# Adaptive-norm transformer block with two gated feed-forwards and two attention branches

A Trainium2 kernel in Tile, and a series of changes to it. Each change is traced through the code, then its result is given.

The kernel keeps 512 tokens of width 1024 in `x`, and most matmul operands as a rounded high part and a remainder, so that `mm3` adds three products into one PSUM bank. `first_units` builds the first modulation and feed-forward columns in a fixed order; `layer` then runs the rest of the first feed-forward, `mix` with its two attention branches, the second feed-forward and the final norm. In `down` each token's sum of squares becomes `rstd`, and `norm_token` queues a `turn_token`, which transposes that token and writes its columns of `hH` and `hL` for the next stage. Most weights arrive on the sync queue through the `raw`, `wh` and `wl` rings, while `ada_vector` generators advance beside the matmuls. Tile places every semaphore and gives out slots tag by tag, and `manual_schedule` holds PE to code order.

## The inputs

The reference program's inputs, by name, type and shape:

~~~text
x: float32 [1, 512, 1024]
c: float32 [1, 1024]
positions: int32 [1, 512]
w_ada: float32 [1, 1024, 9216]
b_ada: float32 [1, 9216]
ffn1_norm: float32 [1, 1024]
ffn1_w_in: float32 [1, 1024, 5632]
ffn1_w_out: float32 [1, 2816, 1024]
mix_norm: float32 [1, 1024]
w_in: float32 [1, 1024, 4000]
mla_q_norm: float32 [1, 256]
mla_w_uq: float32 [1, 256, 768]
mla_kv_norm: float32 [1, 128]
mla_w_ukv: float32 [1, 128, 1024]
rel_bias: float32 [1, 513, 8]
w_branch_a: float32 [1, 512, 1024]
w_branch_b: float32 [1, 512, 1024]
w_out: float32 [1, 1024, 1024]
ffn2_norm: float32 [1, 1024]
ffn2_w_in: float32 [1, 1024, 5632]
ffn2_w_out: float32 [1, 2816, 1024]
final_norm: float32 [1024]
~~~

## The kernel

This version passes the check below.

~~~python
import math
from contextlib import ExitStack
import numpy as np
import concourse.bass as bass
import concourse.tile as tile
from concourse import mybir
from concourse.masks import make_identity
F32 = mybir.dt.float32
F32R = mybir.dt.float32r
I32 = mybir.dt.int32
AF = mybir.ActivationFunctionType
ALU = mybir.AluOpType
AX = mybir.AxisListType
PSUM = bass.MemoryType.PSUM
P = 128
S = 512
D = 1024
NT = S // P
KT = D // P
FF = 2816
NF = FF // P
F0 = 3
HEADS = 8
NOPE, ROPE = 64, 32
QD = NOPE + ROPE
HROPE = ROPE // 2
LAT = 256 + 128 + 32
EPS = 1e-6
BIG = 1e30
MLA_SCALE = QD ** -0.5
CA_SCALE = 64 ** -0.5
COL_FFN1, COL_MIX, COL_FFN2, COL_Q, COL_KV, COL_C = 0, 8, 16, 24, 26, 27
COL_B = 35
EARLY = 2
LAG_DOWN, LAG_OUT = 2, 0
EARLY_UP, FLUSH_UP = 3, (0, 2)
FLUSH_LAT = {0: 2, 1: 1}
GA = 5
MLA_PLAN = "f2 t0 f2 t1 s0 s1 f1 v0 s2 f1 t2 v1 f2 s3 t3 f1 v2 f1 v3"
TURN_PLAN = "f2 t0 f2 t1 s0 s1 f2 v0 s2 f2 t2 v1 f2 s3 t3 f2 v2 f2 v3"
CA_PLAN = "f2 t0 f2 t1 s0 s1 f2 s2 f2 v0 t2 f2 v1 s3 t3 f2 v2 f1 v3"
END_PLAN = "f3 t0 f2 t1 s0 s1 f2 v0 s2 f2 t2 v1 f2 s3 t3 f2 v2 f0 v3"
NCOL = COL_B + 72
def split_bits(value, bits, parts):
    out = []
    for _ in range(parts - 1):
        _, e = math.frexp(value)
        q = 2.0 ** (e - bits)
        piece = math.floor(value / q) * q
        out.append(piece)
        value -= piece
    out.append(float(np.float32(value)))
    return out
class Head:
    def __init__(self, blk, h, scores, mask, v, out):
        self.blk, self.nc, self.h, self.scores_into, self.mask, self.out = blk, blk.nc, h, scores, mask, out
        self.probs = blk.sc4((P, 10 * P))
        self.st = blk.stat()
        self.v = v
        self.offs = [P * (qi * (qi + 1) // 2) for qi in range(NT)]
        self.pts = {}
    def scores(self, qi):
        nc = self.nc
        n, o = (qi + 1) * P, self.offs[qi]
        s = self.blk.bank("s")
        self.scores_into(s, qi, n)
        p = self.probs[:, o:o + n]
        low, tot, inv = (self.st[:, 4 * qi + i:4 * qi + i + 1] for i in range(3))
        nc.vector.tensor_tensor_reduce(
            p, s[:, :n], self.mask[:, (NT - 1 - qi) * P:], 1.0, 3.0e38, ALU.add, ALU.min, low)
        nc.scalar.activation(p, p, AF.Exp, scale=-1.0, bias=low, accum_out=tot)
        nc.vector.reciprocal(inv, tot)
        nc.vector.tensor_scalar(p, p, inv, None, op0=ALU.mult)
    def turn(self, kb):
        nc = self.nc
        n = (NT - kb) * P
        pt = self.blk.bank("t")
        for i, qi in enumerate(range(kb, NT)):
            o = self.offs[qi] + kb * P
            nc.tensor.transpose(pt[:, i * P:(i + 1) * P], self.probs[:, o:o + P], self.blk.ident)
        pair = self.blk.slot([P, 2, 512], F32R, "pt")
        ph, pl = pair[:, 0], pair[:, 1]
        nc.scalar.copy(ph[:, :n], pt[:, :n])
        nc.vector.tensor_tensor(pl[:, :n], pt[:, :n], ph[:, :n].bitcast(F32), op=ALU.subtract)
        self.pts[kb] = ph, pl
    def values(self, kb):
        mm = self.nc.tensor.matmul
        if kb == 0:
            self.vs = self.blk.v_parts(self.v, self.h)
            self.o = self.blk.bank("o")
        n = (NT - kb) * P
        for i, part in enumerate(self.pts[kb]):
            mm(self.o[:, kb * P:], self.vs[:, kb], part[:, :n], start=kb == 0 and i == 0, stop=kb == NT - 1 and i == 1)
    def finish(self):
        nc, blk, h = self.nc, self.blk, self.h
        o32, b = blk.o32[:, h // 2 % 2], (h % 2) * 64
        main, rest = slice(b, b + 64), slice(64 - b, 128 - b)
        nc.scalar.copy(o32[main], self.o[rest])
        nc.vector.tensor_tensor(o32[main], self.o[main], o32[main], op=ALU.add)
        if h % 2:
            self.out.append(blk.slot([P, 2, S], F32R, "o_hl"))
            blk.split(o32, self.out[-1][:, 0], self.out[-1][:, 1])
class Fill:
    def __init__(self, ahead):
        self.jobs, self.ready, self.run, self.ahead = [], [], None, ahead
    def add(self, prepare, run):
        self.jobs.append((prepare, run))
    def look(self, n):
        while self.jobs and len(self.ready) < n:
            prepare, run = self.jobs.pop(0)
            self.ready.append((run, prepare()))
    def __call__(self, n):
        while n > 0:
            if self.run is None:
                self.look(1)
                if not self.ready:
                    return
                run, units = self.ready.pop(0)
                self.run = run(units)
                self.look(self.ahead)
            try:
                next(self.run)
                n -= 1
            except StopIteration:
                self.run = None
    def drain(self):
        self(1 << 30)
class Block:
    def __init__(self, tc, io, ctx):
        self.tc, self.nc, self.io = tc, tc.nc, io
        nc = self.nc
        self.fix = ctx.enter_context(tc.tile_pool(name="fix", bufs=1))
        self.ring = ctx.enter_context(tc.tile_pool(name="ring", bufs=3))
        self.main = ctx.enter_context(tc.tile_pool(name="main", bufs=NF))
        self.ps = ctx.enter_context(tc.tile_pool(name="ps", bufs=2, space=PSUM))
        fix = self.fix
        self.x = fix.tile([P, NT, D], F32, tag="x16", name="x_sb")
        dram = ctx.enter_context(tc.tile_pool(name="dram", bufs=1, space=bass.MemoryType.DRAM))
        self.x_home = [dram.tile([P, D], F32, name=f"x_home{t}") for t in range(NT)]
        self.hH = fix.tile([P, KT, S], F32R, name="h_hi")
        self.hL = fix.tile([P, KT, S], F32R, name="h_lo")
        self.ident = fix.tile([P, P], F32, name="ident")
        self.ones = fix.tile([P, P], F32R, name="ones")
        self.cols = fix.tile([P, NCOL], F32, name="cols_sb")
        self.cact = fix.tile([P, KT], F32, name="cact")
        self.neghalf = fix.tile([P, 4], F32, name="neghalf")
        self.scale = [fix.tile([P, KT], F32, name=f"scale{i}") for i in range(3)]
        self.shift = [fix.tile([P, KT], F32, name=f"shift{i}") for i in range(3)]
        self.cos = fix.tile([P, NT, HROPE], F32, name="cos_sb")
        self.sin = fix.tile([P, NT, HROPE], F32, name="sin_sb")
        self.ss = fix.tile([P, NT, 2], F32, name="ss")
        self.rstd = fix.tile([P, NT], F32, name="rstd")
        make_identity(nc, self.ident)
        nc.gpsimd.memset(self.ones.bitcast(F32), 1.0)
        nc.gpsimd.memset(self.neghalf, -0.5)
    def bank(self, tag):
        return self.ps.tile([P, 512], F32, tag=tag, name="ps_" + tag, bufs={"mm": 3, "o": 1}.get(tag, 2))
    def slot(self, shape, dtype, name):
        return self.main.tile(list(shape), dtype, tag="slot", name=name, bufs=NF)
    def sc4(self, shape=(P, D), dtype=F32):
        return self.ring.tile(list(shape), dtype, tag="sc4", name="sc4")
    def raw(self, n, src):
        t = self.ring.tile([P, n], F32, tag="raw", name="raw", bufs=4)
        self.nc.sync.dma_start(t, src)
        return t
    def split(self, src, hi, lo, low_engine=None):
        nc = self.nc
        nc.scalar.copy(hi, src)
        (low_engine or nc.vector).tensor_tensor(lo, src, hi.bitcast(F32), op=ALU.subtract)
    def unit(self, n, src, low_engine=None, store=None):
        raw = self.raw(n, src)
        if store:
            hi, lo = (store([P, n], F32R, "w" + p) for p in "hl")
        else:
            hi = self.ring.tile([P, n], F32R, tag="wh", name="wh")
            lo = self.ring.tile([P, n], F32R, tag="wl", name="wl")
        self.split(raw, hi, lo, low_engine or self.low_engine)
        return hi, lo
    def mm3(self, ps, lhs, rhs, start, stop):
        (lh, ll), (rh, rl) = lhs, rhs
        mm = self.nc.tensor.matmul
        mm(ps, lh, rh, start=start, stop=False)
        mm(ps, lh, rl, start=False, stop=False)
        mm(ps, ll, rh, start=False, stop=stop)
    def rsqrt(self, out, mean):
        nc = self.nc
        n = mean.shape[-1]
        nc.gpsimd.tensor_tensor(out, mean, self.neghalf[:, :n], op=ALU.pow)
    def square_half(self, t, hf, junk):
        self.nc.scalar.activation(
            junk, self.x[:, t, hf * 512:(hf + 1) * 512], AF.Square,
            scale=1.0 / 32.0, accum_out=self.ss[:, t, hf:hf + 1])
    def token_rstd(self, t):
        nc = self.nc
        nc.vector.tensor_scalar(self.ss[:, t, 0:1], self.ss[:, t, 0:1], EPS, None, op0=ALU.add)
        nc.vector.tensor_tensor(self.ss[:, t, 0:1], self.ss[:, t, 0:1], self.ss[:, t, 1:2], op=ALU.add)
        self.rsqrt(self.rstd[:, t:t + 1], self.ss[:, t, 0:1])
    def norm_token(self, t, which, xn):
        nc = self.nc
        nc.vector.tensor_scalar(xn, self.x[:, t], self.rstd[:, t:t + 1], None, op0=ALU.mult)
        self.pending.append(lambda: self.turn_token(t, which, xn))
    def flush(self):
        if self.pending:
            self.pending.pop(0)()
    def turn_token(self, t, which, xn):
        nc = self.nc
        h32 = xn.rearrange("p (k c) -> p k c", k=KT)
        for g in range(2):
            pt = self.bank("t")
            for j in range(4):
                nc.tensor.transpose(pt[:, j * P:(j + 1) * P], xn[:, (4 * g + j) * P:(4 * g + j + 1) * P], self.ident)
            for j in range(4):
                k = 4 * g + j
                sc, sh = self.scale[which][:, k:k + 1], self.shift[which][:, k:k + 1]
                if j == 0:
                    nc.vector.tensor_scalar(h32[:, k], pt[:, j * P:(j + 1) * P], sc, sh, op0=ALU.mult, op1=ALU.add)
                else:
                    nc.scalar.activation(h32[:, k], pt[:, j * P:(j + 1) * P], AF.Identity, scale=sc, bias=sh)
        ts = slice(t * P, (t + 1) * P)
        self.split(h32, self.hH[:, :, ts], self.hL[:, :, ts])
    def ada_step(self, acc, j, w, first=False):
        if first:
            self.nc.vector.tensor_scalar(acc, w, self.cact[:, j:j + 1], None, op0=ALU.mult)
        else:
            self.nc.vector.scalar_tensor_tensor(acc, w, self.cact[:, j:j + 1], acc, op0=ALU.mult, op1=ALU.add)
    def ada_columns(self, acc, vec):
        nc = self.nc
        res = self.ring.tile([P, KT], F32, tag="adac", name="adac", bufs=2)
        for g in range(0, KT, 4):
            pt = self.bank("t")
            for j in range(4):
                nc.tensor.transpose(pt[:, j * P:(j + 1) * P], acc[:, (g + j) * P:(g + j + 1) * P], self.ident)
            nc.vector.tensor_reduce(res[:, g:g + 4], pt.rearrange("p (j c) -> p j c", j=4), axis=AX.X, op=ALU.add)
        b = COL_B + KT * vec
        nc.vector.tensor_tensor(res, res, self.cols[:, b:b + KT], op=ALU.add)
        return res
    def ada_rows(self, acc, out):
        nc = self.nc
        hi, lo = self.sc4(dtype=F32R), self.sc4(dtype=F32R)
        self.split(acc, hi, lo)
        for hf in range(2):
            cs = slice(hf * 512, (hf + 1) * 512)
            ps = self.bank("t")
            nc.tensor.matmul(ps, self.ones, hi[:, cs], start=True, stop=False)
            nc.tensor.matmul(ps, self.ones, lo[:, cs], start=False, stop=True)
            nc.scalar.mul(out[:, cs], ps, 0.5)
    def ada_vector(self, vec):
        io, nc = self.io, self.nc
        layer, kind = divmod(vec, 3)
        acc = self.main.tile([P, D], F32, tag="ada", name="ada_acc", bufs=1)
        if kind == 2:
            nc.gpsimd.memset(acc, 0.0)
            nc.scalar.dma_start(acc[0:1], io["b_ada"][:, vec * D:(vec + 1) * D])
        for j in range(KT):
            self.ada_step(acc, j, self.raw(D, io["w_ada"][j * P:(j + 1) * P, vec * D:(vec + 1) * D]), j == 0 and kind < 2)
            yield j == KT - 1
        if kind == 2:
            self.gate[layer] = self.fix.tile([P, D], F32, tag="gate", name="gate_bc", bufs=2)
            self.ada_rows(acc, self.gate[layer])
        else:
            res = self.ada_columns(acc, vec)
            if kind == 0:
                nc.vector.tensor_copy(self.shift[layer], res)
            else:
                col = (COL_FFN1, COL_MIX, COL_FFN2)[layer]
                nc.vector.scalar_tensor_tensor(
                    self.scale[layer], res, 1.0, self.cols[:, col:col + KT], op0=ALU.add, op1=ALU.mult)
        yield
    def vectors(self, vecs):
        for vec in vecs:
            yield from self.ada_vector(vec)
    @staticmethod
    def advance(gen, n):
        for _ in range(n):
            if next(gen, None):
                break
    def rope_angles(self):
        nc, io = self.nc, self.io
        n = NT * HROPE
        work = self.sc4((P, 4, n))
        pos_i = self.ring.tile([P, NT], I32, tag="posi", name="pos_i", bufs=1)
        freq, pos = work[:, 3, :HROPE], work[:, 3, HROPE:HROPE + NT]
        nc.scalar.dma_start(pos_i, io["pos"])
        nc.scalar.dma_start(freq, io["freq"])
        nc.vector.tensor_copy(pos, pos_i)
        ang, q, r = (work[:, i] for i in range(3))
        for t in range(NT):
            nc.vector.tensor_scalar(ang[:, t * HROPE:(t + 1) * HROPE], freq, pos[:, t:t + 1], None, op0=ALU.mult)
        magic = 1.5 * 2.0 ** 23
        nc.vector.tensor_scalar(q, ang, 1.0 / (2.0 * math.pi), magic, op0=ALU.mult, op1=ALU.add)
        nc.vector.tensor_scalar(q, q, magic, None, op0=ALU.subtract)
        big = magic * 2.0 ** 11
        nc.vector.tensor_scalar(r, q, big, big, op0=ALU.add, op1=ALU.subtract)
        nc.vector.tensor_tensor(q, q, r, op=ALU.subtract)
        for piece in split_bits(2.0 * math.pi, 12, 4):
            for part in (r, q):
                nc.vector.scalar_tensor_tensor(ang, part, -piece, ang, op0=ALU.mult, op1=ALU.add)
        lim = 3.1415925
        nc.vector.tensor_scalar(ang, ang, lim, -lim, op0=ALU.min, op1=ALU.max)
        sin = self.sin.rearrange("p t f -> p (t f)")
        cos = self.cos.rearrange("p t f -> p (t f)")
        nc.scalar.activation(sin, ang, AF.Sin)
        nc.scalar.activation(q, ang, AF.Sin, scale=0.5)
        nc.vector.tensor_tensor(q, q, q, op=ALU.mult)
        nc.vector.tensor_scalar(cos, q, -2.0, 1.0, op0=ALU.mult, op1=ALU.add)
    def start(self):
        nc, io = self.nc, self.io
        nc.scalar.dma_start(self.cols, io["cols"])
        engines = {getattr(mybir.EngineType, e) for e in ("PE", "SP", "DVE", "Activation", "Pool")}
        with self.tc.manual_schedule(engines=engines):
            return self.first_units()
    def first_units(self):
        nc, io = self.nc, self.io
        ones = self.ones.bitcast(F32)[:, 0:1]
        gain, bsc = self.cols[:, COL_FFN1:COL_FFN1 + KT], self.cols[:, COL_B + KT:COL_B + 2 * KT]
        base = self.ring.tile([P, KT], F32, tag="adac", name="base", bufs=2)
        banks = [self.bank(tag) for tag in ("mm", "mm", "mm", "o", "s", "s")]
        turned = [self.slot([P, 2, S], F32, "xn_t") for _ in range(KT // 2)]
        xns = [self.slot([P, D], F32, "xn0") for _ in range(NT)]
        accs, raws, units, pts, pas = {}, {}, {}, {}, {}
        def load_ada(k):
            parts = []
            for g in range(2):
                parts.append(self.slot([P, D], F32, "w_first"))
                nc.sync.dma_start(parts[-1], io["w_first"][k, g])
            accs[k] = self.slot([P, 2 * P], F32, "ada0"), parts
        def load_w(k):
            raws[k] = self.raw(2 * F0 * P, io["w1_first"][k])
        def split_w(k):
            hi = self.ring.tile([P, 2 * F0 * P], F32R, tag="wh", name="wh")
            lo = self.ring.tile([P, 2 * F0 * P], F32R, tag="wl", name="wl")
            self.split(raws.pop(k), hi, lo, nc.gpsimd)
            units[k] = hi, lo
        def steps(k, js):
            if k < KT:
                acc, parts = accs[k]
                for j in js:
                    self.ada_step(acc, j, parts[j // 4][:, j % 4 * 2 * P:(j % 4 + 1) * 2 * P], j == 0)
        def turn(k, ts=range(NT)):
            if k not in pts:
                pts[k] = self.bank("t")
            for t in ts:
                nc.tensor.transpose(pts[k][:, t * P:(t + 1) * P], xns[t][:, k * P:(k + 1) * P], self.ident)
        def keep(k):
            nc.scalar.copy(turned[k // 2][:, k % 2], pts.pop(k))
        def gather(k):
            acc, _ = accs.pop(k)
            pas[k] = self.bank("t")
            for i in range(2):
                nc.tensor.matmul(pas[k][:, i:i + 1], acc[:, i * P:(i + 1) * P], ones, start=True, stop=True)
        def vectors(k):
            pa = pas.pop(k)
            sh, sc = self.shift[0][:, k:k + 1], self.scale[0][:, k:k + 1]
            nc.vector.tensor_scalar(sh, pa[:, 0:1], self.cols[:, COL_B + k:COL_B + k + 1], None, op0=ALU.add)
            nc.vector.tensor_scalar(sc, pa[:, 1:2], gain[:, k:k + 1], base[:, k:k + 1], op0=ALU.mult, op1=ALU.add)
            return sc, sh
        def modulate(k, src, sc, sh, between=None):
            h32 = self.sc4((P, S)) if k < KT - 1 else self.main.tile([P, S], F32, tag="ada", name="h32", bufs=1)
            nc.scalar.activation(h32, src, AF.Identity, scale=sc, bias=sh)
            if between:
                between()
            self.split(h32, self.hH[:, k], self.hL[:, k])
        def mms(k, group):
            (hi, lo), (h, l) = units[k], (self.hH[:, k], self.hL[:, k])
            for n, (left, right) in enumerate(((hi, h), (hi, l), (lo, h))):
                for i in group:
                    nc.tensor.matmul(banks[i], left[:, i * P:(i + 1) * P], right,
                                     start=k == 0 and n == 0, stop=k == KT - 1 and n == 2)
        def square(t):
            nc.scalar.activation(xns[t], self.x[:, t], AF.Square, scale=1.0 / 32.0, accum_out=self.ss[:, t, 0:1])
        def rstd(t):
            nc.vector.tensor_scalar(self.ss[:, t, 1:2], self.ss[:, t, 0:1], EPS, None, op0=ALU.add)
            self.rsqrt(self.rstd[:, t:t + 1], self.ss[:, t, 1:2])
        def normed(t):
            nc.vector.tensor_scalar(xns[t], self.x[:, t], self.rstd[:, t:t + 1], None, op0=ALU.mult)
        load_ada(0)
        for t in range(NT):
            nc.sync.dma_start(self.x[:, t], io["x"][t * P:(t + 1) * P])
        load_ada(1)
        load_w(0)
        for k in range(1, 4):
            if k > 1:
                load_ada(k)
            load_w(k)
        nc.scalar.activation(self.cact, self.cols[:, COL_C:COL_C + KT], AF.Silu)
        nc.vector.scalar_tensor_tensor(base, bsc, 1.0, gain, op0=ALU.add, op1=ALU.mult)
        for t in range(NT):
            square(t)
        steps(0, range(KT))
        rstd(0)
        rstd(1)
        gather(0)
        normed(0)
        rstd(2)
        sc, sh = vectors(0)
        normed(1)
        turn(0, (0, 1))
        turn(1, (0, 1))
        normed(2)
        rstd(3)
        normed(3)
        turn(0, (2, 3))
        modulate(0, pts.pop(0), sc, sh, lambda: steps(1, range(4)))
        split_w(0)
        turn(1, (2, 3))
        keep(1)
        for j in range(4):
            steps(1, (j + 4,))
            steps(2, (j,))
        turn(2)
        keep(2)
        split_w(1)
        for k in range(KT):
            if 4 <= k + 3 < KT:
                load_ada(k + 3)
                load_w(k + 3)
            pairs = [((k + 2, j + 4), (k + 3, j)) for j in range(4)]
            def ahead(js):
                for j in js:
                    for kk, jj in pairs[j]:
                        steps(kk, (jj,))
            early = EARLY if k else 3
            mms(k, range(early))
            if k < KT - 1:
                gather(k + 1)
                sc, sh = vectors(k + 1)
                modulate(k + 1, turned[(k + 1) // 2][:, (k + 1) % 2], sc, sh, lambda: ahead(range(2)))
                ahead(range(2, 4))
            if k + 3 < KT:
                turn(k + 3)
                keep(k + 3)
            if k + 2 < KT:
                split_w(k + 2)
            mms(k, range(early, 2 * F0))
        return banks
    def swiglu(self, psg, psu):
        nc = self.nc
        sc = self.sc4((P, 2, S))
        nc.scalar.activation(sc[:, 0], psg, AF.Silu)
        nc.vector.tensor_tensor(sc[:, 1], sc[:, 0], psu, op=ALU.mult)
        act = self.slot([P, 2, S], F32R, "act")
        self.split(sc[:, 1], act[:, 0], act[:, 1])
        return act
    def ffn_up(self, w1, fs, side, early=0, flush=()):
        jobs = [(f, gu) for f in fs for gu in range(2)]
        ps, units, acts = {}, {}, []
        def mms(job, ns):
            hi, lo = units[job]
            for k in range(KT):
                cs = slice(k * P, (k + 1) * P)
                self.mm3(ps[job][:, ns], (hi[:, cs], lo[:, cs]), (self.hH[:, k, ns], self.hL[:, k, ns]),
                         k == 0, k == KT - 1)
        for i, job in enumerate(jobs):
            f, gu = job
            units[job] = self.unit(D, w1[f, gu])
            ps[job] = self.bank("o" if f % 2 and gu else "mm")
            if i < early:
                if i in flush:
                    self.flush()
                mms(job, slice(0, S // 2))
                if i < early - 1:
                    continue
                for late in jobs[:early]:
                    mms(late, slice(S // 2, S))
            else:
                mms(job, slice(0, S))
            while len(acts) < len(fs) and (fs[len(acts)], 1) in ps:
                n = fs[len(acts)]
                acts.append(self.swiglu(ps[n, 0], ps[n, 1]))
                side(n)
        return acts
    def down(self, lhs, nk, w2, gate, tail, after, lag=0, store=None):
        nc = self.nc
        nu = nk // 2
        def mms(u, unit, t, ps, js=(0, 1)):
            hi, lo = unit
            for j in js:
                k = 2 * u + j
                cs = slice(j * 512, (j + 1) * 512)
                self.mm3(ps[t], lhs(k, t), (hi[:, cs], lo[:, cs]), k == 0, k == nk - 1)
        for hf in range(2):
            cs = slice(hf * 512, (hf + 1) * 512)
            ps = [self.bank(tag) for tag in (("mm", "mm", "mm", "o") if hf else ("s", "s", "t", "t"))]
            held = []
            for u in range(nu):
                unit = self.unit(D, w2[hf][:, 2 * u:2 * u + 2], store=store if hf else None)
                if u < nu - (tail if hf else 1):
                    for t in range(NT):
                        mms(u, unit, t, ps)
                else:
                    held.append((u, unit))
            for t in range(NT):
                for n, (u, j) in enumerate((u, j) for u in range(len(held)) for j in range(2)):
                    if hf and t > 1 and n == lag:
                        self.flush()
                    mms(*held[u], t, ps, (j,))
                y32 = self.sc4()
                y = y32[:, cs]
                nc.vector.tensor_tensor(y, ps[t], gate[:, cs], op=ALU.mult)
                nc.vector.tensor_tensor(self.x[:, t, cs], self.x[:, t, cs], y, op=ALU.add)
                self.square_half(t, hf, y)
                if hf:
                    self.token_rstd(t)
                    after(t, y32)
    def v_parts(self, v, h):
        nc = self.nc
        vs = self.vs[:, h % 2]
        o = (h % 2) * 64
        for i in range(2):
            src, dst = v[i][:, :, h * 64:(h + 1) * 64], vs[:, 2 * i:2 * i + 2]
            hi, lo = dst[:, :, o:o + 64], dst[:, :, 64 - o:128 - o]
            nc.scalar.copy(hi, src)
            nc.gpsimd.tensor_tensor(lo, src, hi.bitcast(F32), op=ALU.subtract)
        return vs
    def projection(self, src, evacuate):
        def run(unit):
            hi, lo = unit
            ps = self.bank("mm")
            for k in range(KT):
                cs = slice(k * P, (k + 1) * P)
                self.mm3(ps, (hi[:, cs], lo[:, cs]), (self.hH[:, k], self.hL[:, k]), k == 0, k == KT - 1)
                if k == KT - 1:
                    evacuate(ps)
                yield
        self.fill.add(lambda: self.unit(D, src), run)
    def branch(self, o, src, evacuate):
        def run(unit, m0):
            hi, lo = unit
            for m in (m0, m0 + 1):
                ps = self.bank("mm")
                for k in range(4):
                    cs = slice((m - m0) * 512 + k * P, (m - m0) * 512 + (k + 1) * P)
                    self.mm3(ps, (hi[:, cs], lo[:, cs]), (o[k][:, 0], o[k][:, 1]), k == 0, k == 3)
                    if k == 3:
                        evacuate(m, ps)
                    yield
        return [(lambda m0=m0: self.unit(D, src[:, m0:m0 + 2]), lambda unit, m0=m0: run(unit, m0)) for m0 in range(0, KT, 2)]
    def stat(self):
        return self.main.tile([P, 16], F32, tag="stat", name="stat", bufs=4)
    def latents(self, t, wlat, lat_q, lat_kv, kpe, flush):
        nc = self.nc
        ts = slice(t * P, (t + 1) * P)
        ps = self.bank("s")
        for k in range(KT):
            if k == flush:
                self.flush()
            hi, lo = wlat[k // 2]
            cs = slice(k % 2 * LAT, (k % 2 + 1) * LAT)
            self.mm3(ps[:, :LAT], (self.hH[:, k, ts], self.hL[:, k, ts]), (hi[:, cs], lo[:, cs]), k == 0, k == KT - 1)
        st = self.stat()
        lat = self.sc4((P, 2, 384))
        nc.scalar.activation(lat[:, 0, :256], ps[:, :256], AF.Square, scale=1.0 / 16.0, accum_out=st[:, 0:1])
        nc.scalar.activation(lat[:, 0, 256:], ps[:, 256:384], AF.Square, accum_out=st[:, 1:2])
        nc.vector.tensor_scalar(st[:, 1:2], st[:, 1:2], 1.0 / 128.0, None, op0=ALU.mult)
        nc.vector.tensor_scalar(st[:, 0:2], st[:, 0:2], EPS, None, op0=ALU.add)
        self.rsqrt(st[:, 2:4], st[:, 0:2])
        nc.vector.tensor_scalar(lat[:, 0, :256], ps[:, :256], st[:, 2:3], None, op0=ALU.mult)
        nc.vector.tensor_scalar(lat[:, 0, 256:], ps[:, 256:384], st[:, 3:4], None, op0=ALU.mult)
        nc.scalar.copy(kpe[:, t], ps[:, 384:LAT])
        yield
        pt = self.bank("mm")
        for j in range(3):
            js = slice(j * P, (j + 1) * P)
            nc.tensor.transpose(pt[:, js], lat[:, 0, js], self.ident)
        for j in range(3):
            js = slice(j * P, (j + 1) * P)
            nc.scalar.mul(lat[:, 1, js], pt[:, js], self.cols[:, COL_Q + j:COL_Q + j + 1])
        both = lat[:, 1, :256].rearrange("p (j c) -> p j c", j=2)
        self.split(both, lat_q[0][:, :, ts], lat_q[1][:, :, ts])
        self.split(lat[:, 1, 256:], lat_kv[:, 0, ts], lat_kv[:, 1, ts])
    def rotate(self, v, cos, sin, shape):
        x1, x2 = v
        a, b, c, d = (self.rot[:, i, :math.prod(shape)] for i in range(4))
        if len(shape) > 1:
            a, b, c, d = (z.rearrange("p (h f) -> p h f", h=shape[0]) for z in (a, b, c, d))
        tt = self.nc.vector.tensor_tensor
        tt(a, x1, cos, op=ALU.mult)
        tt(b, x2, sin, op=ALU.mult)
        tt(c, x1, sin, op=ALU.mult)
        tt(d, x2, cos, op=ALU.mult)
        tt(x1, a, b, op=ALU.subtract)
        tt(x2, c, d, op=ALU.add)
    def mla_inputs(self, kpe):
        nc, io, fill = self.nc, self.io, self.fill
        wlat = []
        for u in range(4):
            raw = self.raw(2 * LAT, io["w_lat"][:, 2 * u:2 * u + 2])
            wlat.append([self.slot([P, 2 * LAT], F32R, "wlat") for _ in range(2)])
            self.split(raw, *wlat[-1])
        lat_q = [self.slot([P, 2, S], F32R, "lat_q") for _ in range(2)]
        lat_kv = self.slot([P, 2, S], F32R, "lat_kv")
        self.rot = self.main.tile([P, 4, HEADS * HROPE], F32, tag="ada", name="rot", bufs=1)
        groups = ((0, 512), (512, 256))
        wq_tiles = [self.slot([P, 2, 512], F32R, "wq") for _ in range(3)]
        wq = [[(wq_tiles[k], slice(0, 512)), (wq_tiles[2], slice(k * 256, (k + 1) * 256))] for k in range(2)]
        wkv = [self.slot([P, 2, 512], F32R, "wkv") for _ in range(2)]
        for k in range(2):
            raw = self.raw(768, io["w_uq"][:, k])
            for (tile_, cs), (o, n) in zip(wq[k], groups):
                self.split(raw[:, o:o + n], tile_[:, 0, cs], tile_[:, 1, cs])
        raw = self.raw(D, io["w_ukv"])
        for g in range(2):
            self.split(raw[:, g * 512:(g + 1) * 512], wkv[g][:, 0], wkv[g][:, 1])
        q_tok, k_tok, v_a = [], [], []
        def queries(t):
            ts = slice(t * P, (t + 1) * P)
            q_tok.append(self.slot([P, HEADS * QD], F32, "q_tok"))
            q = q_tok[t]
            for g, (o, n) in enumerate(groups):
                ps = self.bank("mm")
                for k in range(2):
                    tile_, cs = wq[k][g]
                    self.mm3(ps[:, :n], (lat_q[0][:, k, ts], lat_q[1][:, k, ts]), (tile_[:, 0, cs], tile_[:, 1, cs]),
                             k == 0, k == 1)
                nc.scalar.mul(q[:, o:o + n], ps[:, :n], -MLA_SCALE)
            v = q.rearrange("p (h d) -> p h d", h=HEADS)
            cos = self.cos[:, t].unsqueeze(1).to_broadcast([P, HEADS, HROPE])
            sin = self.sin[:, t].unsqueeze(1).to_broadcast([P, HEADS, HROPE])
            self.rotate((v[:, :, NOPE:NOPE + HROPE], v[:, :, NOPE + HROPE:]), cos, sin, [HEADS, HROPE])
        def keys_values(t):
            ts = slice(t * P, (t + 1) * P)
            for g, (dst, name) in enumerate(((k_tok, "k_tok"), (v_a, "v_a"))):
                if t % 2 == 0:
                    dst.append(self.slot([P, 2, 512], F32, name))
                ps = self.bank("mm")
                self.mm3(ps, (lat_kv[:, 0, ts], lat_kv[:, 1, ts]), (wkv[g][:, 0], wkv[g][:, 1]), True, True)
                nc.scalar.copy(dst[t // 2][:, t % 2], ps)
        parts = []
        for t in range(NT):
            nc.scalar.dma_start(self.x_home[t], self.x[:, t])
            parts.append(self.latents(t, wlat, lat_q, lat_kv, kpe, FLUSH_LAT.get(t)))
        first = lambda t: next(parts[t])
        def second(t):
            next(parts[t], None)
            self.rotate((kpe[:, t, :HROPE], kpe[:, t, HROPE:]), self.cos[:, t], self.sin[:, t], [HROPE])
        first(0)
        first(1)
        second(0)
        first(2)
        second(1)
        queries(0)
        keys_values(0)
        first(3)
        second(2)
        queries(1)
        keys_values(1)
        fill(2)
        second(3)
        queries(2)
        keys_values(2)
        fill(2)
        queries(3)
        keys_values(3)
        fill(3)
        return q_tok, k_tok, v_a
    def ca_pair(self, pr):
        nc, io = self.nc, self.io
        pair = []
        def evacuate(kind, ps):
            if not kind:
                pair.append([self.slot([P, 2, S], F32R, "ca_q")])
            else:
                pair[0] += [self.slot([P, 2, S], F32R, "ca_k") for _ in range(2)]
            for i in range(2):
                m, o = slice(i * 64, i * 64 + 64), slice(64 - i * 64, 128 - i * 64)
                if kind == 0:
                    q = pair[0][0][:, i]
                    nc.scalar.mul(q[m], ps[m], -CA_SCALE)
                    nc.vector.scalar_tensor_tensor(
                        q[o], ps[m], -CA_SCALE, q[m].bitcast(F32), op0=ALU.mult, op1=ALU.subtract)
                else:
                    kh, kl = pair[0][1 + i][:, 0], pair[0][1 + i][:, 1]
                    nc.scalar.copy(kh[m], ps[m])
                    nc.scalar.copy(kh[o], ps[m])
                    nc.vector.tensor_tensor(kl[m], ps[m], kh[m].bitcast(F32), op=ALU.subtract)
                    nc.vector.tensor_tensor(kl[o], ps[m], kh[m].bitcast(F32), op=ALU.subtract)
        for kind in range(2):
            self.projection(io["w_ca"][kind, pr], lambda ps, kind=kind: evacuate(kind, ps))
        return pair
    def ca_values(self, v_b):
        nc, io = self.nc, self.io
        def run(units, c):
            for t in range(NT):
                ts = slice(t * P, (t + 1) * P)
                ps = self.bank("mm")
                for k in range(KT):
                    hi, lo = units[k // 4]
                    cs = slice(k % 4 * 256, (k % 4 + 1) * 256)
                    self.mm3(ps[:, :256], (self.hH[:, k, ts], self.hL[:, k, ts]), (hi[:, cs], lo[:, cs]), k == 0, k == KT - 1)
                    if k == KT - 1:
                        nc.scalar.copy(v_b[t // 2][:, t % 2, c * 256:(c + 1) * 256], ps[:, :256])
                    if k % 2:
                        yield
        for c in range(2):
            self.fill.add(lambda c=c: [self.unit(D, io["w_cav"][c][:, 4 * u:4 * u + 4]) for u in range(2)],
                          lambda units, c=c: run(units, c))
    def cycle(self, cur, nxt, plan):
        if nxt:
            nxt = nxt()
        for op in plan.split():
            if op[0] == "f":
                self.fill(int(op[1:]))
            elif op[0] == "s":
                if nxt:
                    nxt.scores(int(op[1]))
            else:
                getattr(cur, {"t": "turn", "v": "values"}[op[0]])(int(op[1]))
        cur.finish()
        return nxt
    def mix(self, after):
        nc = self.nc
        self.fill = Fill(2)
        merged = self.attention()
        self.low_engine = nc.vector
        self.x = self.fix.tile([P, NT, D], F32, tag="x16", name="x_back")
        for t in range(NT):
            nc.scalar.dma_start(self.x[:, t], self.x_home[t])
        def lhs(k, t):
            ts = slice(t * P, (t + 1) * P)
            return merged[k][:, 0, ts], merged[k][:, 1, ts]
        self.down(lhs, KT, self.io["w_out"], self.gate[1], KT // 2, after, LAG_OUT, store=self.slot)
    def attention(self):
        nc, io, fill = self.nc, self.io, self.fill
        gate = []
        def gate_a(m, ps):
            if not gate:
                gate.append(self.fix.tile([P, KT, S], F32, tag="x16", name="gate_a"))
            nc.scalar.activation(gate[0][:, m], ps, AF.Tanh, scale=0.5)
        pairs = [self.ca_pair(0)]
        v_b = [self.slot([P, 2, 512], F32, "v_b") for _ in range(2)]
        self.ca_values(v_b)
        for m in range(KT):
            if m == GA:
                pairs.append(self.ca_pair(1))
            self.projection(io["w_gate"][0, m], lambda ps, m=m: gate_a(m, ps))
        kpe = self.main.tile([P, NT, ROPE], F32, tag="kpe", name="kpe", bufs=1)
        q_tok, k_tok, v_a = self.mla_inputs(kpe)
        self.low_engine = nc.gpsimd
        masks = self.slot([P, 2, 512], F32, "masks")
        self.vs = self.fix.tile([P, 2, NT, P], F32R, tag="gate", name="vs", bufs=2)
        self.o32 = self.main.tile([P, 2, 512], F32, tag="ada", name="o32", bufs=1)
        zmask = masks[:, 0]
        nc.gpsimd.memset(zmask, 0.0)
        nc.gpsimd.memset(zmask[:64, 448:], BIG)
        kT = self.slot([P, 2, S], F32R, "kT")
        qT = self.slot([P, 2, S], F32R, "qT")
        pk = self.bank("t")
        for t in range(NT):
            nc.tensor.transpose(pk[:ROPE, t * P:(t + 1) * P], kpe[:, t], self.ident)
        nc.scalar.copy(kT[NOPE:QD, 0], pk[:ROPE])
        nc.vector.tensor_tensor(kT[NOPE:QD, 1], pk[:ROPE], kT[NOPE:QD, 0].bitcast(F32), op=ALU.subtract)
        o_a, o_b = [], []
        kh, kl = kT[:, 0], kT[:, 1]
        qh, ql = qT[:QD, 0], qT[:QD, 1]
        def mla_head(h):
            pq, pk = self.bank("t"), self.bank("t")
            for t in range(NT):
                ts = slice(t * P, (t + 1) * P)
                nc.tensor.transpose(pq[:QD, ts], q_tok[t][:, h * QD:(h + 1) * QD], self.ident)
            for t in range(NT):
                ts = slice(t * P, (t + 1) * P)
                nc.tensor.transpose(pk[:NOPE, ts], k_tok[t // 2][:, t % 2, h * NOPE:(h + 1) * NOPE], self.ident)
            nc.scalar.copy(qh, pq[:QD])
            nc.vector.tensor_tensor(ql, pq[:QD], qh.bitcast(F32), op=ALU.subtract)
            nc.scalar.copy(kh[:NOPE], pk[:NOPE])
            nc.vector.tensor_tensor(kl[:NOPE], pk[:NOPE], kh[:NOPE].bitcast(F32), op=ALU.subtract)
            def scores(s, qi, n):
                qs = slice(qi * P, (qi + 1) * P)
                self.mm3(s[:, :n], (qh[:, qs], ql[:, qs]), (kh[:QD, :n], kl[:QD, :n]), True, True)
            return Head(self, h, scores, zmask, v_a, o_a)
        def ca_head(h):
            while not pairs[h // 2] or len(pairs[h // 2][0]) < 3:
                fill(1)
            q, *ks = pairs[h // 2][0]
            k = ks[h % 2]
            bias = masks[:, (h + 1) % 2]
            nc.scalar.dma_start(bias, io["rel"][h])
            nc.gpsimd.tensor_scalar(bias, bias, -1.0, 0.0, op0=ALU.mult, op1=ALU.add)
            nc.gpsimd.memset(bias[:64, 448:], BIG)
            def scores(s, qi, n):
                qs = slice(qi * P, (qi + 1) * P)
                nc.tensor.matmul(s[:, :n], q[:, h % 2, qs], k[:, 0, :n], start=True, stop=False)
                nc.tensor.matmul(s[:, :n], q[:, h % 2, qs], k[:, 1, :n], start=False, stop=True)
            return Head(self, h, scores, bias, v_b, o_b)
        cur = mla_head(0)
        fill(5)
        for qi in range(NT):
            cur.scores(qi)
            fill(1 if qi < NT - 1 else 3)
        for h in range(1, HEADS):
            cur = self.cycle(cur, lambda: mla_head(h), MLA_PLAN)
        def gated_a(m, ps):
            nc.vector.scalar_tensor_tensor(gate[0][:, m], gate[0][:, m], 1.0, ps, op0=ALU.add, op1=ALU.mult)
        ya = self.branch(o_a, io["w_br_a"], gated_a)
        fill.jobs += ya[:1]
        pairs += [self.ca_pair(2), self.ca_pair(3)]
        fill.jobs += ya[1:]
        cur = self.cycle(cur, lambda: ca_head(0), TURN_PLAN)
        for h in range(1, HEADS):
            cur = self.cycle(cur, lambda: ca_head(h), CA_PLAN)
        merged = {}
        tbs = {}
        def gate_b(m, ps):
            tbs[m] = self.sc4((P, 2, 512))
            nc.scalar.activation(tbs[m][:, 0], ps, AF.Tanh, scale=0.5)
        def merge(m, ps):
            tb = tbs.pop(m)
            nc.vector.scalar_tensor_tensor(tb[:, 1], tb[:, 0], 1.0, ps, op0=ALU.add, op1=ALU.mult)
            nc.gpsimd.tensor_tensor(tb[:, 0], tb[:, 1], gate[0][:, m], op=ALU.add)
            merged[m] = self.slot([P, 2, S], F32R, "merged")
            self.split(tb[:, 0], merged[m][:, 0], merged[m][:, 1])
        yb = self.branch(o_b, io["w_br_b"], merge)
        for m in range(KT):
            self.projection(io["w_gate"][1, m], lambda ps, m=m: gate_b(m, ps))
            if m % 2:
                fill.jobs.append(yb[m // 2])
        self.cycle(cur, None, END_PLAN)
        fill.drain()
        return merged
    def build(self):
        nc, io = self.nc, self.io
        self.gate = {}
        self.low_engine = nc.vector
        self.pending = []
        banks = self.start()
        with self.tc.manual_schedule(engines={mybir.EngineType.PE}):
            self.layer(banks)
    def layer(self, banks):
        nc, io = self.nc, self.io
        acts = [self.swiglu(banks[2 * i], banks[2 * i + 1]) for i in range(F0)]
        self.rope_angles()
        gen = self.vectors((2, 4, 3, 5, 7, 6))
        acts += self.ffn_up(io["w1a"], range(F0, NF), lambda f: self.advance(gen, 3))
        for _ in range(3):
            self.advance(gen, 99)
        def lhs(k, t):
            ts = slice(t * P, (t + 1) * P)
            return acts[k][:, 0, ts], acts[k][:, 1, ts]
        self.down(lhs, NF, io["w2a"], self.gate[0], 3, lambda t, xn: self.norm_token(t, 1, xn), LAG_DOWN)
        self.mix(lambda t, xn: self.norm_token(t, 2, xn))
        fin = self.fix.tile([P, D], F32, tag="gate", name="final_gain", bufs=2)
        nc.scalar.dma_start(fin, io["final"].to_broadcast([P, D]))
        def finish(t, o32):
            z = self.slot([P, D], F32, "out")
            nc.gpsimd.tensor_tensor(z[:, :512], self.x[:, t, :512], fin[:, :512], op=ALU.mult)
            nc.vector.tensor_tensor(z[:, 512:], self.x[:, t, 512:], fin[:, 512:], op=ALU.mult)
            nc.scalar.mul(z[:, :512], z[:, :512], self.rstd[:, t:t + 1])
            nc.sync.dma_start(io["out"][t * P:(t + 1) * P, :512], z[:, :512])
            nc.vector.tensor_scalar(z[:, 512:], z[:, 512:], self.rstd[:, t:t + 1], None, op0=ALU.mult)
            nc.scalar.dma_start(io["out"][t * P:(t + 1) * P, 512:], z[:, 512:])
        gen = self.vectors((8,))
        acts[:] = self.ffn_up(io["w1b"], range(NF), lambda f: self.advance(gen, f >= 4), early=EARLY_UP, flush=FLUSH_UP)
        for _ in range(3):
            self.advance(gen, 99)
        self.down(lhs, NF, io["w2b"], self.gate[2], 3, finish)
def emit(tc, io):
    with ExitStack() as ctx:
        Block(tc, io, ctx).build()
def pack(inputs):
    a = {k: np.asarray(v) for k, v in inputs.items()}
    c = np.ascontiguousarray
    out = {}
    out["x"] = c(a["x"][0])
    col = lambda v: v.reshape(-1, P).T
    out["cols"] = c(np.concatenate([
        col(a["ffn1_norm"][0]), col(a["mix_norm"][0]), col(a["ffn2_norm"][0]),
        col(a["mla_q_norm"][0]), col(a["mla_kv_norm"][0]), col(a["c"][0]), col(a["b_ada"][0])], axis=1))
    out["pos"] = c(a["positions"][0].reshape(NT, P).T)
    freq = [float.fromhex(s) for s in FREQ]
    out["freq"] = c(np.broadcast_to(np.array(freq, np.float32), (P, HROPE)))
    wa, ba = a["w_ada"][0], a["b_ada"]
    out["w_ada"], out["b_ada"] = c(wa), c(ba)
    out["w_first"] = c(wa[:, :2 * D].reshape(2, 4, P, 2, KT, P).transpose(4, 0, 2, 1, 3, 5).reshape(KT, 2, P, 4 * 2 * P))
    for tag, n in (("a", "ffn1"), ("b", "ffn2")):
        w1 = a[n + "_w_in"][0].reshape(KT, P, 2, NF, P)
        out["w1" + tag] = c(w1.transpose(3, 2, 1, 0, 4).reshape(NF, 2, P, D))
        if tag == "a":
            out["w1_first"] = c(w1[:, :, :, :F0].transpose(0, 1, 3, 2, 4).reshape(KT, P, 2 * F0 * P))
        w2 = a[n + "_w_out"][0].reshape(NF, P, 2, 512)
        out["w2" + tag] = c(w2.transpose(2, 1, 0, 3))
    w = a["w_in"][0]
    kmaj = lambda m: m.reshape(KT, P, -1).transpose(1, 0, 2)
    out["w_lat"] = c(kmaj(w[:, :LAT]))
    tiles = lambda m: m.reshape(KT, P, -1, P).transpose(2, 1, 0, 3).reshape(-1, P, D)
    out["w_ca"] = c(np.stack([tiles(w[:, LAT:LAT + 512]), tiles(w[:, LAT + 512:LAT + 1024])]))
    out["w_cav"] = c(kmaj(w[:, LAT + 1024:LAT + 1536]).reshape(P, KT, 2, 256).transpose(2, 0, 1, 3))
    g0 = LAT + 1536
    out["w_gate"] = c(np.stack([tiles(w[:, g0:g0 + D]), tiles(w[:, g0 + D:g0 + 2 * D])]))
    out["w_uq"] = c(a["mla_w_uq"][0].reshape(2, P, 768).transpose(1, 0, 2))
    kv = a["mla_w_ukv"][0].reshape(P, HEADS, 2, 64)
    out["w_ukv"] = c(kv.transpose(0, 2, 1, 3).reshape(P, D))
    r = a["rel_bias"][0][::-1]
    r = np.pad(r, ((511 - 256, 0), (0, 0)), mode="edge").T
    out["rel"] = c(np.stack([r[:, P - 1 - p:P - 1 - p + S] for p in range(P)], axis=1))
    for n in ("a", "b"):
        out["w_br_" + n] = c(a["w_branch_" + n][0].reshape(4, P, KT, P).transpose(1, 2, 0, 3).reshape(P, KT, 512))
    out["w_out"] = c(a["w_out"][0].reshape(KT, P, 2, 512).transpose(2, 1, 0, 3))
    out["final"] = c(a["final_norm"][None])
    return out
FREQ = (
    "0x1.000000p+0", "0x1.1feb34p-1", "0x1.43d136p-2", "0x1.6c310ep-3", "0x1.99999ap-4", "0x1.ccab86p-5",
    "0x1.030dc4p-5", "0x1.235a72p-6", "0x1.47ae14p-7", "0x1.708938p-8", "0x1.9e7c6ep-9", "0x1.d22a50p-10",
    "0x1.0624dep-10", "0x1.26d42cp-11", "0x1.4b96bep-12", "0x1.74eea6p-13",
)
def kernel(**inputs):
    import concourse.bacc as bacc
    from concourse.bass_utils import run_bass_kernel_spmd
    nc = bacc.Bacc("TRN2", target_bir_lowering=False, num_devices=1)
    arrays = pack(inputs)
    io = {}
    for name, v in arrays.items():
        io[name] = nc.dram_tensor(name, v.shape, mybir.dt.from_np(v.dtype), kind="ExternalInput").ap()
    io["out"] = nc.dram_tensor("out", (S, D), F32, kind="ExternalOutput").ap()
    with tile.TileContext(nc) as tc:
        emit(tc, io)
    r = run_bass_kernel_spmd(nc, [arrays], core_ids=[0])
    return r.results[0]["out"].reshape(1, S, D)
~~~

## The check

Each version is built for the chip and then run in the instruction-level simulator with its race detector on. The run must end, and the outputs must be finite and agree with the reference within bounds. A version can fail by a data race (a PSUM bank conflict among them), a semaphore race, a deadlock, NaN or inf, wrong values, a read of memory that it has not written, or a refusal by the build. The simulator fills memory that was never written with NaN and refuses most reads of bytes that still belong to an earlier tile. Tile gives a tile its slot at its first write; tiles of one tag take their slots in the order in which the code first writes them, while other ready work may be reordered; a deadlock over slots is found when the kernel is built.

## Change 1, to the kernel above

~~~diff
--- before.py
+++ after.py
@@ -490,10 +490,8 @@
                 else:
                     held.append((u, unit))
             for t in range(NT):
-                for n, (u, j) in enumerate((u, j) for u in range(len(held)) for j in range(2)):
-                    if hf and t > 1 and n == lag:
-                        self.flush()
-                    mms(*held[u], t, ps, (j,))
+                for u, unit in held:
+                    mms(u, unit, t, ps)
                 y32 = self.sc4()
                 y = y32[:, cs]
                 nc.vector.tensor_tensor(y, ps[t], gate[:, cs], op=ALU.mult)
@@ -537,13 +535,11 @@
         return [(lambda m0=m0: self.unit(D, src[:, m0:m0 + 2]), lambda unit, m0=m0: run(unit, m0)) for m0 in range(0, KT, 2)]
     def stat(self):
         return self.main.tile([P, 16], F32, tag="stat", name="stat", bufs=4)
-    def latents(self, t, wlat, lat_q, lat_kv, kpe, flush):
+    def latents(self, t, wlat, lat_q, lat_kv, kpe):
         nc = self.nc
         ts = slice(t * P, (t + 1) * P)
         ps = self.bank("s")
         for k in range(KT):
-            if k == flush:
-                self.flush()
             hi, lo = wlat[k // 2]
             cs = slice(k % 2 * LAT, (k % 2 + 1) * LAT)
             self.mm3(ps[:, :LAT], (self.hH[:, k, ts], self.hL[:, k, ts]), (hi[:, cs], lo[:, cs]), k == 0, k == KT - 1)
@@ -628,7 +624,7 @@
         parts = []
         for t in range(NT):
             nc.scalar.dma_start(self.x_home[t], self.x[:, t])
-            parts.append(self.latents(t, wlat, lat_q, lat_kv, kpe, FLUSH_LAT.get(t)))
+            parts.append(self.latents(t, wlat, lat_q, lat_kv, kpe))
         first = lambda t: next(parts[t])
         def second(t):
             next(parts[t], None)
~~~

The change removes the `self.flush()` calls from `down` and `latents`, leaving only those in `ffn_up`, while `norm_token` still appends to `self.pending`. Two things are to be checked: whether every queued `turn_token` runs before the matmuls that read its columns of `hH` and `hL`, and whether each queued `xn` still owns its `sc4` slot when `turn_token` reads it.

In the first feed-forward's `down`, four `norm_token` calls each append one entry. The pops left are in `ffn_up`: the `w1a` call has `flush=()`, and the `w1b` call, with `(0, 2)`, pops two. No `turn_token` precedes `latents`, which would read the first feed-forward's `hH`: wrong values, but slots stop the build first.

Entries 0 and 1 are read only under `w1b`, so their `y32` tiles hold two of the three `sc4` slots through `attention`. Head 0's `self.probs` takes the third. In `MLA_PLAN`, `s0` and `s1` of head 1 fill both `s` banks, and emptying them writes head 1's `probs`, which has no slot.

PE keeps code order under `manual_schedule`. Its step `s2` needs a third `s` bank; `t2` and `t3`, the last readers of head 0's `probs`, stand behind it, and the `turn_token` calls further behind. So `s2` waits for a bank, the banks for an `sc4` slot, and every `sc4` slot for PE work behind `s2`. The circle is closed.

Verdict: it deadlocks.

Result: the version deadlocked.

~~~text
DeadlockException: Deadlock detected!
Tile final_gain_6257 (needed by I-6258, InstDMACopy from kernel.py::838) is waiting for a slot of tag 'gate' of pool 'fix' (bufs=2); all of that tag's slots are held by gate_bc_1630, vs_3296.
Tile wh_3341 (needed by I-3343, InstTensorCopy from kernel.py::168) is waiting for a slot of tag 'wh' (without tag= or offset=, a tile's tag is its name) of pool 'ring' (bufs=3); all of that tag's slots are held by wh_3178, wh_3184, wh_3335.
Tile raw_4018 (needed by I-4019, InstDMACopy from kernel.py::164) is waiting for a slot of tag 'raw' (without tag= or offset=, a tile's tag is its name) of pool 'ring' (bufs=4); all of that tag's slots are held by raw_3339, raw_3412, raw_3658, raw_3918.
[cut]
~~~

## Change 2, to the kernel above

~~~diff
--- before.py
+++ after.py
@@ -32,6 +32,7 @@
 COL_FFN1, COL_MIX, COL_FFN2, COL_Q, COL_KV, COL_C = 0, 8, 16, 24, 26, 27
 COL_B = 35
 EARLY = 2
+TURN_DVE = 1
 LAG_DOWN, LAG_OUT = 2, 0
 EARLY_UP, FLUSH_UP = 3, (0, 2)
 FLUSH_LAT = {0: 2, 1: 1}
@@ -193,7 +194,7 @@
     def token_rstd(self, t):
         nc = self.nc
         nc.vector.tensor_scalar(self.ss[:, t, 0:1], self.ss[:, t, 0:1], EPS, None, op0=ALU.add)
-        nc.vector.tensor_tensor(self.ss[:, t, 0:1], self.ss[:, t, 0:1], self.ss[:, t, 1:2], op=ALU.add)
+        nc.gpsimd.tensor_tensor(self.ss[:, t, 0:1], self.ss[:, t, 0:1], self.ss[:, t, 1:2], op=ALU.add)
         self.rsqrt(self.rstd[:, t:t + 1], self.ss[:, t, 0:1])
     def norm_token(self, t, which, xn):
         nc = self.nc
@@ -205,6 +206,7 @@
     def turn_token(self, t, which, xn):
         nc = self.nc
         h32 = xn.rearrange("p (k c) -> p k c", k=KT)
+        ts = slice(t * P, (t + 1) * P)
         for g in range(2):
             pt = self.bank("t")
             for j in range(4):
@@ -212,12 +214,12 @@
             for j in range(4):
                 k = 4 * g + j
                 sc, sh = self.scale[which][:, k:k + 1], self.shift[which][:, k:k + 1]
-                if j == 0:
+                if j < TURN_DVE:
                     nc.vector.tensor_scalar(h32[:, k], pt[:, j * P:(j + 1) * P], sc, sh, op0=ALU.mult, op1=ALU.add)
                 else:
                     nc.scalar.activation(h32[:, k], pt[:, j * P:(j + 1) * P], AF.Identity, scale=sc, bias=sh)
-        ts = slice(t * P, (t + 1) * P)
-        self.split(h32, self.hH[:, :, ts], self.hL[:, :, ts])
+            ks = slice(4 * g, 4 * g + 4)
+            self.split(h32[:, ks], self.hH[:, ks, ts], self.hL[:, ks, ts])
     def ada_step(self, acc, j, w, first=False):
         if first:
             self.nc.vector.tensor_scalar(acc, w, self.cact[:, j:j + 1], None, op0=ALU.mult)
@@ -265,7 +267,7 @@
                 col = (COL_FFN1, COL_MIX, COL_FFN2)[layer]
                 nc.vector.scalar_tensor_tensor(
                     self.scale[layer], res, 1.0, self.cols[:, col:col + KT], op0=ALU.add, op1=ALU.mult)
-        yield
+        yield True
     def vectors(self, vecs):
         for vec in vecs:
             yield from self.ada_vector(vec)
@@ -467,7 +469,7 @@
             while len(acts) < len(fs) and (fs[len(acts)], 1) in ps:
                 n = fs[len(acts)]
                 acts.append(self.swiglu(ps[n, 0], ps[n, 1]))
-                side(n)
+            side(i)
         return acts
     def down(self, lhs, nk, w2, gate, tail, after, lag=0, store=None):
         nc = self.nc
@@ -830,7 +832,7 @@
         acts = [self.swiglu(banks[2 * i], banks[2 * i + 1]) for i in range(F0)]
         self.rope_angles()
         gen = self.vectors((2, 4, 3, 5, 7, 6))
-        acts += self.ffn_up(io["w1a"], range(F0, NF), lambda f: self.advance(gen, 3))
+        acts += self.ffn_up(io["w1a"], range(F0, NF), lambda i: self.advance(gen, 1 + i % 2))
         for _ in range(3):
             self.advance(gen, 99)
         def lhs(k, t):
@@ -849,7 +851,7 @@
             nc.vector.tensor_scalar(z[:, 512:], z[:, 512:], self.rstd[:, t:t + 1], None, op0=ALU.mult)
             nc.scalar.dma_start(io["out"][t * P:(t + 1) * P, 512:], z[:, 512:])
         gen = self.vectors((8,))
-        acts[:] = self.ffn_up(io["w1b"], range(NF), lambda f: self.advance(gen, f >= 4), early=EARLY_UP, flush=FLUSH_UP)
+        acts[:] = self.ffn_up(io["w1b"], range(NF), lambda i: self.advance(gen, i >= 8 and i % 2), early=EARLY_UP, flush=FLUSH_UP)
         for _ in range(3):
             self.advance(gen, 99)
         self.down(lhs, NF, io["w2b"], self.gate[2], 3, finish)
~~~

The change splits `hH` and `hL` per half in `turn_token`, moves an add in `token_rstd` to `nc.gpsimd`, and paces `ada_vector` per job with a final `yield True`. Two things are to be checked: whether the first half's in-place writes to `h32` leave the untransposed half of `xn` intact, and whether the generators write every `scale`, `shift` and `gate` before its readers.

`h32` is a view of `xn` whose block `k` is columns `k * P` to `(k + 1) * P`. At `g` 0 the transposes read blocks 0 to 3 into `pt`, and the writes go to `h32[:, k]` with `k = 4 * g + j`, again blocks 0 to 3. Blocks 4 to 7 are first overwritten at `g` 1, after their own transposes. `ks` names the four blocks just modulated, so two splits cover all eight. The first half leaves the second intact. The moved add still meets `rsqrt` through `ss[:, t, 0:1]`, which Tile orders.

A vector yields eight times in its loop, true at the eighth, then once more, now true. Even jobs take one step and odd jobs up to two, cut short by a true yield. The first vector ends at job 6 and each later one six jobs on, so the sixth ends at job 36 of 0 to 37, before `down`. For vector 8, the odd jobs 9 to 25 give its nine steps, before the last `down` reads `gate[2]`.

Verdict: it passes the check.

Result: the version passed the check.

## Change 3, to the kernel above

~~~diff
--- before.py
+++ after.py
@@ -253,7 +253,8 @@
             nc.scalar.dma_start(acc[0:1], io["b_ada"][:, vec * D:(vec + 1) * D])
         for j in range(KT):
             self.ada_step(acc, j, self.raw(D, io["w_ada"][j * P:(j + 1) * P, vec * D:(vec + 1) * D]), j == 0 and kind < 2)
-            yield j == KT - 1
+            yield
+        yield True
         if kind == 2:
             self.gate[layer] = self.fix.tile([P, D], F32, tag="gate", name="gate_bc", bufs=2)
             self.ada_rows(acc, self.gate[layer])
@@ -841,13 +842,11 @@
         fin = self.fix.tile([P, D], F32, tag="gate", name="final_gain", bufs=2)
         nc.scalar.dma_start(fin, io["final"].to_broadcast([P, D]))
         def finish(t, o32):
-            z = self.slot([P, D], F32, "out")
-            nc.gpsimd.tensor_tensor(z[:, :512], self.x[:, t, :512], fin[:, :512], op=ALU.mult)
-            nc.vector.tensor_tensor(z[:, 512:], self.x[:, t, 512:], fin[:, 512:], op=ALU.mult)
-            nc.scalar.mul(z[:, :512], z[:, :512], self.rstd[:, t:t + 1])
-            nc.sync.dma_start(io["out"][t * P:(t + 1) * P, :512], z[:, :512])
-            nc.vector.tensor_scalar(z[:, 512:], z[:, 512:], self.rstd[:, t:t + 1], None, op0=ALU.mult)
-            nc.scalar.dma_start(io["out"][t * P:(t + 1) * P, 512:], z[:, 512:])
+            for hf in range(2):
+                cs = slice(hf * 512, (hf + 1) * 512)
+                nc.vector.scalar_tensor_tensor(
+                    o32[:, cs], self.x[:, t, cs], self.rstd[:, t:t + 1], fin[:, cs], op0=ALU.mult, op1=ALU.mult)
+                nc.sync.dma_start(io["out"][t * P:(t + 1) * P, cs], o32[:, cs])
         gen = self.vectors((8,))
         acts[:] = self.ffn_up(io["w1b"], range(NF), lambda f: self.advance(gen, f >= 4), early=EARLY_UP, flush=FLUSH_UP)
         for _ in range(3):
~~~

The change moves the true yield of `ada_vector` to a separate `yield True` after the loop, and makes `finish` compute each output half in `o32` with one vector instruction. Two things are to be checked: whether the `advance` calls still complete every vector before its readers, and whether `o32` keeps its `sc4` slot until both output DMAs have read it.

A vector now has ten yields: eight in the loop, `yield True`, and the last one, before which the result is stored. The first `ffn_up` makes 19 calls of `advance(gen, 3)`. Three calls reach the first vector's true yield; each further four reach the next one, by steps 10, 1, 2, then 3 to 5, then 6 to 8, then 9. After 19 calls the fifth vector, 7, stands at `yield True`. The first `advance(gen, 99)` stores it and stops in vector 6; the second stores vector 6. For vector 8, `f` 4 to 13 give ten single steps. All precede their readers.

`o32` is the `y32` that `down` took with `self.sc4()`. Its upper half holds the `Square` output, which the vector write follows; its lower half is first written here. Both DMAs access `o32`, so its release comes after both. Four tokens share three slots: token 3's tile waits until an earlier token's DMAs are done, and these need only that token's `x` and `rstd`, and `fin`. The slot always comes back.

Verdict: it passes the check.

Result: the version passed the check.

## Change 4, on top of change 3

~~~diff
--- before.py
+++ after.py
@@ -32,9 +32,6 @@
 COL_FFN1, COL_MIX, COL_FFN2, COL_Q, COL_KV, COL_C = 0, 8, 16, 24, 26, 27
 COL_B = 35
 EARLY = 2
-LAG_DOWN, LAG_OUT = 2, 0
-EARLY_UP, FLUSH_UP = 3, (0, 2)
-FLUSH_LAT = {0: 2, 1: 1}
 GA = 5
 MLA_PLAN = "f2 t0 f2 t1 s0 s1 f1 v0 s2 f1 t2 v1 f2 s3 t3 f1 v2 f1 v3"
 TURN_PLAN = "f2 t0 f2 t1 s0 s1 f2 v0 s2 f2 t2 v1 f2 s3 t3 f2 v2 f2 v3"
@@ -198,12 +195,6 @@
     def norm_token(self, t, which, xn):
         nc = self.nc
         nc.vector.tensor_scalar(xn, self.x[:, t], self.rstd[:, t:t + 1], None, op0=ALU.mult)
-        self.pending.append(lambda: self.turn_token(t, which, xn))
-    def flush(self):
-        if self.pending:
-            self.pending.pop(0)()
-    def turn_token(self, t, which, xn):
-        nc = self.nc
         h32 = xn.rearrange("p (k c) -> p k c", k=KT)
         for g in range(2):
             pt = self.bank("t")
@@ -254,7 +245,6 @@
         for j in range(KT):
             self.ada_step(acc, j, self.raw(D, io["w_ada"][j * P:(j + 1) * P, vec * D:(vec + 1) * D]), j == 0 and kind < 2)
             yield
-        yield True
         if kind == 2:
             self.gate[layer] = self.fix.tile([P, D], F32, tag="gate", name="gate_bc", bufs=2)
             self.ada_rows(acc, self.gate[layer])
@@ -456,8 +446,6 @@
             units[job] = self.unit(D, w1[f, gu])
             ps[job] = self.bank("o" if f % 2 and gu else "mm")
             if i < early:
-                if i in flush:
-                    self.flush()
                 mms(job, slice(0, S // 2))
                 if i < early - 1:
                     continue
@@ -470,12 +458,12 @@
                 acts.append(self.swiglu(ps[n, 0], ps[n, 1]))
                 side(n)
         return acts
-    def down(self, lhs, nk, w2, gate, tail, after, lag=0, store=None):
+    def down(self, lhs, nk, w2, gate, tail, after, store=None):
         nc = self.nc
         nu = nk // 2
-        def mms(u, unit, t, ps, js=(0, 1)):
+        def mms(u, unit, t, ps):
             hi, lo = unit
-            for j in js:
+            for j in range(2):
                 k = 2 * u + j
                 cs = slice(j * 512, (j + 1) * 512)
                 self.mm3(ps[t], lhs(k, t), (hi[:, cs], lo[:, cs]), k == 0, k == nk - 1)
@@ -491,10 +479,8 @@
                 else:
                     held.append((u, unit))
             for t in range(NT):
-                for n, (u, j) in enumerate((u, j) for u in range(len(held)) for j in range(2)):
-                    if hf and t > 1 and n == lag:
-                        self.flush()
-                    mms(*held[u], t, ps, (j,))
+                for u, unit in held:
+                    mms(u, unit, t, ps)
                 y32 = self.sc4()
                 y = y32[:, cs]
                 nc.vector.tensor_tensor(y, ps[t], gate[:, cs], op=ALU.mult)
@@ -538,13 +524,11 @@
         return [(lambda m0=m0: self.unit(D, src[:, m0:m0 + 2]), lambda unit, m0=m0: run(unit, m0)) for m0 in range(0, KT, 2)]
     def stat(self):
         return self.main.tile([P, 16], F32, tag="stat", name="stat", bufs=4)
-    def latents(self, t, wlat, lat_q, lat_kv, kpe, flush):
+    def latents(self, t, wlat, lat_q, lat_kv, kpe):
         nc = self.nc
         ts = slice(t * P, (t + 1) * P)
         ps = self.bank("s")
         for k in range(KT):
-            if k == flush:
-                self.flush()
             hi, lo = wlat[k // 2]
             cs = slice(k % 2 * LAT, (k % 2 + 1) * LAT)
             self.mm3(ps[:, :LAT], (self.hH[:, k, ts], self.hL[:, k, ts]), (hi[:, cs], lo[:, cs]), k == 0, k == KT - 1)
@@ -629,7 +613,7 @@
         parts = []
         for t in range(NT):
             nc.scalar.dma_start(self.x_home[t], self.x[:, t])
-            parts.append(self.latents(t, wlat, lat_q, lat_kv, kpe, FLUSH_LAT.get(t)))
+            parts.append(self.latents(t, wlat, lat_q, lat_kv, kpe))
         first = lambda t: next(parts[t])
         def second(t):
             next(parts[t], None)
@@ -711,7 +695,8 @@
     def mix(self, after):
         nc = self.nc
         self.fill = Fill(2)
-        merged = self.attention()
+        with self.tc.manual_schedule(engines={mybir.EngineType.PE}):
+            merged = self.attention()
         self.low_engine = nc.vector
         self.x = self.fix.tile([P, NT, D], F32, tag="x16", name="x_back")
         for t in range(NT):
@@ -719,7 +704,7 @@
         def lhs(k, t):
             ts = slice(t * P, (t + 1) * P)
             return merged[k][:, 0, ts], merged[k][:, 1, ts]
-        self.down(lhs, KT, self.io["w_out"], self.gate[1], KT // 2, after, LAG_OUT, store=self.slot)
+        self.down(lhs, KT, self.io["w_out"], self.gate[1], KT // 2, after, store=self.slot)
     def attention(self):
         nc, io, fill = self.nc, self.io, self.fill
         gate = []
@@ -822,22 +807,16 @@
         nc, io = self.nc, self.io
         self.gate = {}
         self.low_engine = nc.vector
-        self.pending = []
         banks = self.start()
-        with self.tc.manual_schedule(engines={mybir.EngineType.PE}):
-            self.layer(banks)
-    def layer(self, banks):
-        nc, io = self.nc, self.io
         acts = [self.swiglu(banks[2 * i], banks[2 * i + 1]) for i in range(F0)]
         self.rope_angles()
         gen = self.vectors((2, 4, 3, 5, 7, 6))
         acts += self.ffn_up(io["w1a"], range(F0, NF), lambda f: self.advance(gen, 3))
-        for _ in range(3):
-            self.advance(gen, 99)
+        self.advance(gen, 99)
         def lhs(k, t):
             ts = slice(t * P, (t + 1) * P)
             return acts[k][:, 0, ts], acts[k][:, 1, ts]
-        self.down(lhs, NF, io["w2a"], self.gate[0], 3, lambda t, xn: self.norm_token(t, 1, xn), LAG_DOWN)
+        self.down(lhs, NF, io["w2a"], self.gate[0], 3, lambda t, xn: self.norm_token(t, 1, xn))
         self.mix(lambda t, xn: self.norm_token(t, 2, xn))
         fin = self.fix.tile([P, D], F32, tag="gate", name="final_gain", bufs=2)
         nc.scalar.dma_start(fin, io["final"].to_broadcast([P, D]))
@@ -848,9 +827,8 @@
                     o32[:, cs], self.x[:, t, cs], self.rstd[:, t:t + 1], fin[:, cs], op0=ALU.mult, op1=ALU.mult)
                 nc.sync.dma_start(io["out"][t * P:(t + 1) * P, cs], o32[:, cs])
         gen = self.vectors((8,))
-        acts[:] = self.ffn_up(io["w1b"], range(NF), lambda f: self.advance(gen, f >= 4), early=EARLY_UP, flush=FLUSH_UP)
-        for _ in range(3):
-            self.advance(gen, 99)
+        acts[:] = self.ffn_up(io["w1b"], range(NF), lambda f: self.advance(gen, f >= 4), early=3)
+        self.advance(gen, 99)
         self.down(lhs, NF, io["w2b"], self.gate[2], 3, finish)
 def emit(tc, io):
     with ExitStack() as ctx:
~~~

The change runs the transposes inside `norm_token` without `self.pending`, drops `yield True`, uses one final `advance(gen, 99)`, and limits the later PE `manual_schedule` to `attention`. Two things are to be checked: whether the `advance` calls exhaust each generator before its results are read, and whether the PSUM banks and `sc4` slots can always be released under the new PE order.

Each vector now yields nine times, eight in the loop and once after its result is stored, and no yield is true, so `advance` never breaks. The first `ffn_up` makes 19 calls of three steps, 57 against 6 × 9 = 54. For vector 8, `f >= 4` gives 18 steps against 9. Both generators are exhausted before `down` reads a `gate` or `norm_token` a `scale`.

In `norm_token` the transposes, the modulation and `self.split` stand in one call, so the last reader of a token's `y32` precedes the next `self.sc4()`: one open tile against three slots. Each `pt` is read out in the same loop pass, and the two `t` banks of `hf` 0 are emptied before `hf` 1.

Inside `attention` PE keeps code order. At most two `lat` tiles are open, since `second(0)` precedes `first(2)`; a cycle has two `probs`; `END_PLAN` has one `probs` and one `tbs` tile, and `fill.drain()` two `tbs`. An `s` bank is emptied without PE. With `early=3` three `mm` banks and three `wh` slots stay open, and they wait for transposes and weight loads that stand earlier. No slot waits on work behind its waiter.

Verdict: it passes the check.

Result: the version passed the check.
